# A change to a kernel

A Trainium2 kernel in raw Bass. Each change is traced through the code before it is run; then its result is given, and at the end why.

## The inputs

From the reference program:

~~~python
D_MODEL = 1024
BATCH = 1
SEQ = 512
DEPTH = 2
GRID_W = 64
EPS = 1e-6
Q_BLOCK = 128
ROPE_THETA = 10000.0
NEG_INF = -1e30
N_GROUPS = 4
GROUP_WIDTH = D_MODEL // N_GROUPS
MIX_WIDTH = N_GROUPS * GROUP_WIDTH
D_FF = 256 * ((8 * D_MODEL // 3 + 255) // 256)
NA_HEAD_DIM = 64
NA_HEADS = GROUP_WIDTH // NA_HEAD_DIM
NA_KH = 8
NA_KW = 16
MLA_HEADS = 4
MLA_V = GROUP_WIDTH // MLA_HEADS
MLA_NOPE = 64
MLA_ROPE = 32
MLA_Q_RANK = D_MODEL // 4
MLA_KV_RANK = D_MODEL // 8
DIFF_HEADS = 4
DIFF_V = GROUP_WIDTH // DIFF_HEADS
DIFF_QK = DIFF_V // 2
GQA_HEADS = 4
GQA_KV_HEADS = 2
GQA_DIM = GROUP_WIDTH // GQA_HEADS
T5_BUCKETS = 32
T5_MAX_DIST = 128
A_IN = 3 * NA_HEADS * NA_HEAD_DIM
B_IN = MLA_Q_RANK + MLA_KV_RANK + MLA_ROPE
C_IN = 3 * DIFF_HEADS * DIFF_V
D_IN = (GQA_HEADS + 2 * GQA_KV_HEADS) * GQA_DIM
IN_WIDTH = A_IN + B_IN + C_IN + D_IN
IN_SPLITS = [A_IN, A_IN + B_IN, A_IN + B_IN + C_IN]
DEPTH_2 = 1
D_MIX = D_MODEL
D_GROUP = D_MIX // 4
HEAD_DIM = 64
def setup_inputs(seed=0):
    out = dict(first_inputs(seed))
    for name, value in second_inputs(seed + 1).items():
        if name != "x":
            out[name + "_2"] = value
    return out
def setup_inputs(seed=0):
    import zlib
    import numpy as np
    out = dict(_drawn_inputs(seed))
    spreads = {}
    factors = {'na_q_norm': 2.801,
     'na_k_norm': 3.006,
     'mla_q_lat_norm': 3.06,
     'mla_q_norm': 3.273,
     'mla_k_norm': 2.911,
     'diff_q_norm': 3.804,
     'diff_k_norm': 3.815,
     'gqa_q_norm': 3.039,
     'b_forget_2': 46.28,
     'rwkv_w2_2': 8.0,
     'rwkv_a0_2': 4.501,
     'rwkv_a2_2': 4.441,
     'rwkv_ln_g_2': 5.867,
     'rwkv_ln_b_2': 8.0,
     'lru_conv_b_2': 4.053,
     'lru_b_a_2': 64.0,
     'lru_b_x_2': 50.524}
    for name, (base, spread) in spreads.items():
        noise = np.random.default_rng([zlib.crc32(name.encode()), seed]).standard_normal(out[name].shape)
        drawn = base * np.exp(spread * noise) if base else spread * noise
        out[name] = jnp.asarray(drawn.astype(out[name].dtype))
    for name, factor in factors.items():
        out[name] = (out[name] * factor).astype(out[name].dtype)
    return out
~~~

## The kernel

This version passes the check below. Parts that the changes do not touch are left out, as marked.

~~~python
from contextlib import ExitStack
import numpy as np
import concourse.bass as bass
from concourse import mybir
F32 = mybir.dt.float32
F32R = mybir.dt.float32r
ALU = mybir.AluOpType
ACT = mybir.ActivationFunctionType
AX = mybir.AxisListType
P = 128
D = 1024
S = 512
DEPTH = 2
GRID_W = 64
EPS = 1e-6
NEG = -1e30
G = D // 4
F = 256 * ((8 * D // 3 + 255) // 256)
KD = D // P
KF = F // P
T = S // P
HEADS = 4
HD = G // HEADS
NA_KH, NA_KW = 8, 16
# ... lines 25 to 45 left out
assert sum(w for _, w in IN_CHUNKS) == IN_W and G == PW == Q_RANK
# ... lines 47 to 68 left out
NA_M = 2 * NA_KH - 2
def attention_pairs():
    tiles = range(T)
# ... lines 72 to 77 left out
    rest, last = diff[2 * T:], list(mla)
# ... lines 79 to 103 left out
TURNS = ([("na", t, None) for t in range(T)] + [("lat", t, None) for t in range(T)] +
# ... lines 105 to 107 left out
TURNS.sort(key=lambda x: -1 if x[2] is None else x[2])
# ... lines 109 to 118 left out
def nth(step, first, every, n):
    k, rest = divmod(step - first, every)
# ... lines 121 to 126 left out
def turn_bank(n):
    kind, j, _ = TURNS[n]
# ... lines 129 to 131 left out
RW_LORA = 32
# ... lines 133 to 135 left out
FORGET = 4 * G
SB_AT = FORGET + HEADS
RW_AT = SB_AT + 4 * G
LORA_AT = RW_AT + 3 * G
RG_AT = LORA_AT + 2 * RW_LORA
# ... lines 141 to 155 stand in the diff
IN2_TOK = [m for m, x in enumerate(IN2_STEPS) if x[1] == "tok"]
IN2_FEAT = [m for m, x in enumerate(IN2_STEPS) if x[1] != "tok"]
# ... lines 158 to 163 stand in the diff
                  ("lru_conv_b_2", 2), ("lru_b_a_2", 2), ("lru_b_x_2", 2), ("lru_lambda_2", 2), ("b_forget_2", 1)):
    COLS2[_name] = sum(n for _, n in COLS2.values()), _n
N_COLS2 = sum(n for _, n in COLS2.values())
CHUNK = HD
N_CHUNK = S // CHUNK
LEVELS = 6
assert 1 << LEVELS == CHUNK
# ... lines 171 to 191 stand in the diff
def norm_at(l, j):
    return 1 + 3 * l + j
# ... lines 194 to 196 left out
def build_program(nc, A, out):
    ctx = ExitStack()
    with ctx:
# ... lines 200 to 206 left out
        def sem(name):
            return ctx.enter_context(nc.semaphore(name))
        xT = sb("xT", [P, KD, S])
        h_hi_at = place[0]
        h_hi = sb("h_hi", [P, KD, S], F32R)
        h_lo_at = place[0]
        h_lo = sb("h_lo", [P, KD, S], F32R)
        spare = sb("spare", [P, 4, S], F32, h_lo_at + 4 * (KD - 4) * S)
        wide_at = place[0]
        wide = sb("wide", [P, KF * S])
# ... lines 217 to 219 left out
        work = sb("work", [P, KF * S])
# ... lines 221 to 226 left out
        probs = sb("probs", [P, 2, S])
        probsT = sb("probsT", [P, 2, S])
# ... lines 229 to 262 left out
        mix_rows = mixed[:, :, :, :].rearrange("p a t n -> p (a t n)").rearrange("p (j s) -> p j s", j=4)
# ... lines 264 to 274 left out
        banks = ctx.enter_context(nc.psum_tensor("bank", [P, 8 * S], F32))
        bank = [banks[:, b * S:(b + 1) * S] for b in range(8)]
        def two_banks(b):
            return banks[:, b * S:(b + 2) * S].rearrange("p (j s) -> p j s", j=2)
        SCORE, TURNED, MIXED, MISC = 0, 2, 4, 6
# ... lines 280 to 374 left out
        t5_flat = t5_bias[:, :, :].rearrange("p h n -> p (h n)")
        na_flat = na_bias[:, :, :].rearrange("p h n -> p (h n)")
        def tiles(flat, j, n):
            return flat[:, j * S:(j + n) * S].rearrange("p (j s) -> p j s", j=n)
        def tokens(flat, j):
            return flat[:, j * S:(j + 2) * S].rearrange("p (t n) -> p t n", t=T)
        def small(name):
            a, n = SMALL[name]
            return na_flat[:, a:a + n]
        def col2(name, j=0, n=1, rows_=P):
            a = COLS2[name][0] + j
            return cols2[0:rows_, a:a + n]
        feat2 = tiles(wide, 0, KF)
        rw_raw = tiles(t5_flat, 0, 7)
        spare_hi = sb("spare_hi", [P, 4, S], F32, h_hi_at + 4 * 2 * S)
# ... lines 390 to 417 stand in the diff
        mix_flat = mixed[:, :, :, :].rearrange("p a t n -> p (a t n)")
# ... lines 419 to 426 left out
        small_loaded = sem("small_loaded")
        cols2_loaded = sem("cols2_loaded")
        in2_done = sem("in2_done")
        in2_tok = sem("in2_tok")
        in2_feat = sem("in2_feat")
        lru_hi = sem("lru_hi")
# ... lines 433 to 444 left out
        turn2 = sem("turn2")
        turn2_copied = sem("turn2_copied")
# ... lines 447 to 463 left out
        lru_done = sem("lru_done")
# ... lines 465 to 471 left out
        kk_root = sem("kk_root")
# ... lines 473 to 478 stand in the diff
        centred = sem("centred")
# ... lines 480 to 507 left out
        def parts(at, k, n, a=0):
# ... lines 509 to 624 left out
        def _(pe):
# ... lines 626 to 771 left out
            def attention(l):
                pe.wait_ge(proj_copied, at_layer(l, N_PROJ, N_PROJ))
                for step in range(N_STEPS):
# ... lines 775 to 786 left out
                    if 0 <= p < N_P:
                        single = PAIRS[p][0] == "diff"
                        if single:
                            pe.wait_ge(pair_ready, at_layer(l, len(DIFF), DIFF.index(p) + 1))
# ... lines 791 to 858 left out
            def project2():
# ... lines 860 to 865 stand in the diff
                        else:
                            pe.wait_ge(in2_feat, IN2_FEAT.index(m - 4) + 1)
# ... lines 868 to 871 left out
                    else:
                        last = product(bank[m % 4][:, :], w_parts(slot(DEPTH, n), KD, P if kind == "lora" else G,
                                                                  slice(t * P, (t + 1) * P)), h_parts(), KD, ready)
                    last.then_inc(in2_done, 1)
                    if m == 0:
# ... lines 877 to 882 stand in the diff
                        pe.wait_ge(turn2_copied, n - 2 - TURN2_RWKV + 1)
                    else:
                        m = n - 2 if n - 2 < TURN2_RWKV else n - 2 - 2 * T
                        pe.wait_ge(y_split, at_layer(DEPTH, 2 * len(MIXERS), m + 1))
                for j, part in enumerate(parts):
                    last = pe.transpose(bank[MISC + n % 2][:, j * P:(j + 1) * P], part, ident[:, :])
                last.then_inc(turn2, 1)
            def lru_gate_products(ct):
# ... lines 891 to 894 left out
                for g, name in enumerate(("w_a", "w_x")):
                    for par in range(2):
                        rows_ = slice(par * HD, (par + 1) * HD)
# ... lines 898 to 900 left out
            def rwkv_rates(ct):
# ... lines 902 to 907 left out
                for g in range(2):
                    rows_ = slice(g * RW_LORA, (g + 1) * RW_LORA)
# ... lines 910 to 912 left out
            def rwkv_key_sums():
                pe.wait_ge(kk_sq, 1)
                pe.wait_ge(rates_ready, 2)
# ... lines 916 to 931 stand in the diff
                    u = step
                    if u < N_FOX:
# ... lines 934 to 955 left out
                    if 0 <= u < N_FOX:
# ... lines 957 to 960 left out
                        for t in range(i + 1):
                            last = pe.matmul(bank[MIXED + u % 2][:, 0:P], probsT[:, u % 2, t * P:(t + 1) * P],
# ... lines 963 to 969 stand in the diff
                    if u < N_FOX:
# ... lines 971 to 975 left out
                        pe.matmul(bank[SCORE + u % 2][:, 0:n], feat2[b:b + HD, SQ_T + h // 2, i * P:(i + 1) * P],
                                  feat2[b:b + HD, SK_T + h // 2, 0:n], start=True, stop=True).then_inc(sb_scores, 1)
# ... lines 978 to 987 left out
                    if 0 <= u < N_FOX:
# ... lines 989 to 992 left out
                        else:
                            pe.wait_ge(fox_taken, N_FOX - 1 + u)
# ... lines 995 to 1004 left out
            def rwkv_turns(t):
                pe.wait_ge(rw_feats, 1)
# ... lines 1007 to 1027 stand in the diff
                        for half in range(2):
                            t0 = (2 * e + ci) * P + half * HD
                            cut, rows_ = slice(t0, t0 + HD), slice(half * HD, (half + 1) * HD)
                            for j, left in enumerate((rw_beta, rw_kappa)):
                                o = j * 2 * P + ci * P + pair * HD
                                for par in range(2):
                                    feat = slice(par * HD, (par + 1) * HD)
# ... lines 1035 to 1037 left out
            def halves(to, left, right):
                for z, unit in enumerate(UNITS):
                    for half in range(2):
                        rows_ = slice(half * HD, (half + 1) * HD)
                        last = pe.matmul(to[rows_, unit_cut(z)], left(rows_, z, *unit), right(rows_, z, *unit),
                                         start=True, stop=True)
                return last
            def rwkv_inverses():
# ... lines 1046 to 1052 stand in the diff
                    halves(bank[LEVEL_U[e]], lambda r, z, *_: level_T[r, e, unit_cut(z)], lambda r, *_: ident[r, r])\
                        .then_inc(level_u[e], 1)
                pe.wait_ge(centred, 1)
                pe.wait_ge(y_split, at_layer(DEPTH, 2 * len(MIXERS), 4))
                for e in range(2):
                    halves(bank[MISC + e],
                           lambda r, z, par, ci, pair: pairs_a[e][r, par, (4 + 2 * ci + pair) * HD:(5 + 2 * ci + pair) * HD],
                           lambda r, z, par, ci, pair: vc_tok[r, 2 * e + ci, unit_cut(2 * pair + par)]).then_inc(fromv_done, 1)
# ... lines 1061 to 1078 left out
                for e in range(2):
                    pe.wait_ge(inverse_ready[e], LEVELS)
                    for z, (par, ci, pair) in enumerate(UNITS):
                        for half in range(2):
                            rows_, o = slice(half * HD, (half + 1) * HD), unit_cut(2 * ci + pair)
# ... lines 1084 to 1088 left out
            def rwkv_out(c, h):
                e, ci, pair, par = c // 2, c % 2, h // 2, h % 2
                o, z = 2 * ci + pair, 4 * par + 2 * ci + pair
                sums = []
                for half in range(2):
                    rows_, g = slice(half * HD, (half + 1) * HD), 2 * c + half
# ... lines 1095 to 1106 left out
            def rwkv_states():
                for g in range(N_CHUNK):
                    c, half = divmod(g, 2)
                    e, ci = divmod(c, 2)
                    rows_ = slice(half * HD, (half + 1) * HD)
# ... lines 1112 to 1116 left out
                    if g:
                        pe.wait_ge(state_ready, g)
                        for par, pair, z, _ in units:
                            feat = slice(par * HD, (par + 1) * HD)
# ... lines 1121 to 1173 left out
        def _(act):
# ... lines 1175 to 1306 left out
            def turn_copy(l, n):
                kind, t, _ = TURNS[n]
                act.wait_ge(turned, at_layer(l, N_TURNED, n + 1))
                whole = bank[MISC + turn_bank(n)]
                if kind == "up":
                    a, w = ((MQ_AT, HEADS * QKD), (KV_AT, HEADS * P))[t % 2]
                    act.copy(proj[:, t // 2, a:a + w], whole[:, 0:w]).then_inc(up_copied, 1)
                    return
                b = whole[:, :].rearrange("p (j s) -> p j s", j=4)
                cut = slice(t * P, (t + 1) * P)
                if kind == "lat":
                    for j in range(2):
                        act.activation(lat_T[j][:, cut], b[:, j, :], ACT.Copy, scale=col("mla_q_lat_norm", j))
                    last = act.activation(lat_T[2][:, cut], b[:, 2, :], ACT.Copy, scale=col("mla_kv_lat_norm"))
                elif kind == "gqa":
                    last = act.copy(qk_T[:, GQ_T:GQ_T + 3, cut], b[:, 0:3, :])
                elif kind == "mla":
                    o = mk_tile(l) if t % 2 else MQ_T
                    last = act.copy(qk_T[0:QKD, o:o + HEADS, t // 2 * P:(t // 2 + 1) * P], b[0:QKD])
                else:
                    o = NA_T if kind == "na" else DF_T
                    act.activation(qk_T[:, o:o + 2, cut], b[:, 0:2, :], ACT.Copy, scale=col(kind + "_q_norm"))
                    last = act.activation(qk_T[:, o + 2:o + 4, cut], b[:, 2:4, :], ACT.Copy, scale=col(kind + "_k_norm"))
                last.then_inc(turn_copied, 1)
# ... lines 1331 to 1393 left out
            def forget_logs():
                act.wait_ge(forget_in, 1)
                act.activation(forget_abs, forget, ACT.Abs)
                act.drain()
                act.activation(forget_abs, forget_abs, ACT.Exp, scale=-1.0)
                act.drain()
                act.activation(forget_abs, forget_abs, ACT.Ln, bias=1.0).then_inc(forget_ln, 1)
            def project2():
                norm_root(norm_at(DEPTH - 1, NEXT_NORM), DEPTH - 1)
                act.wait_ge(diag_ready, spread_at(DEPTH - 1, NEXT_NORM) + 1)
                for m, (n, kind, at, t) in enumerate(IN2_STEPS):
                    act.wait_ge(in2_done, m + 1)
# ... lines 1406 to 1424 stand in the diff
                act.drain()
# ... lines 1426 to 1440 left out
            def lru_roots():
                act.wait_ge(lru_room, 1)
                for ct in range(2):
                    last = act.activation(lru_t[:, ct, :], lru_t[:, ct, :], ACT.Sqrt)
                last.then_inc(lru_root, 1)
# ... lines 1446 to 1452 stand in the diff
            def rwkv_sigmoids(ct):
# ... lines 1454 to 1457 left out
            def rwkv_key_root():
                act.wait_ge(kk_least, 1)
                inverse_root(rw_norm, rw_norm).then_inc(kk_root, 1)
            def rwkv_decays():
                act.wait_ge(decay_logs, 1)
# ... lines 1463 to 1478 stand in the diff
                    u = step
                    if u < N_FOX:
# ... lines 1481 to 1487 left out
                    if u >= 0:
                        n = (FOX_UNITS[u][1] + 1) * P
                        act.wait_ge(fox_turned, u + 1)
# ... lines 1491 to 1497 stand in the diff
                    if u < N_FOX:
# ... lines 1499 to 1509 left out
                    if 0 <= u < N_FOX:
# ... lines 1511 to 1514 left out
                        act.activation(probs[:, u % 2, 0:n], sb_rest[:, u % 2, 0:n], ACT.Exp).then_inc(sb_probs, 1)
                    u = step - 2
                    if u >= 0:
# ... lines 1518 to 1521 left out
                        act.copy(probsT[:, u % 2, 0:n], bank[TURNED + u % 2][:, 0:n]).then_inc(sb_T, 1)
                    beside_stick(step)
            def mixed_copies(m, k):
                for j in range(2):
                    act.wait_ge(turn2, m + j + 1)
                    act.copy(h_hi[:, k + j, :], bank[MISC + (m + j) % 2][:, :]).then_inc(y_hi_ready, 1)
            def beside_stick(step):
# ... lines 1529 to 1531 left out
                if t is not None:
                    for j, (x, y) in enumerate(((v_tok, alpha_tok), (beta_tok, kappa_tok))):
                        m = TURN2_RWKV + 2 * t + j
                        act.wait_ge(turn2, m + 1)
                        act.copy(x[:, t, :], bank[MISC + m % 2][:, 0:G])
                        act.copy(y[:, t, :], bank[MISC + m % 2][:, G:2 * G]).then_inc(turn2_copied, 1)
            def out_root(t):
                act.wait_ge(y_done, t + 1)
                act.activation(y_sq, bank[RW_Y[t % 2]][:, 0:G], ACT.Square).then_inc(yn_sq, 1)
                act.wait_ge(yn_mean, t + 1)
                inverse_root(gn_rs[:, t, :], gn_ms[:, t, :]).then_inc(yn_root, 1)
            def rwkv():
                for e in range(2):
                    act.wait_ge(fromv_done, e + 1)
                    act.copy(from_v[:, e, :], bank[MISC + e][:, :]).then_inc(fromv_ready, 1)
                for v in range(1, LEVELS):
                    for e in range(2):
                        act.wait_ge(level_u[e], v + 1)
                        act.copy(level_U[:, e, :], bank[LEVEL_U[e]][:, :]).then_inc(level_u_ready[e], 1)
# ... lines 1551 to 1558 left out
                    out_root(t)
# ... lines 1560 to 1567 stand in the diff
            mixed_copies(TURN2_STICK, 2)
            rwkv()
# ... lines 1570 to 1578 left out
        def _(dve):
# ... lines 1580 to 1598 left out
            def second_part(first, k, x):
                dve.wait_ge(h_hi_ready, first + k + 1)
                dve.tensor_tensor(h_lo[:, k, :], x, h_hi[:, k, :].bitcast(F32), ALU.subtract).then_inc(h_ready, 1)
# ... lines 1602 to 1617 left out
            def mean_of_squares(n):
                dve.wait_ge(ssq_ready, n + 1)
                dve.tensor_scalar(mean_sq[:, :], bank[MISC][:, 0:T], 1.0 / D, EPS, ALU.mult, ALU.add).then_inc(mean_ready, 1)
# ... lines 1621 to 1643 left out
            def norm_out(l):
                for k in range(KD):
                    last = dve.scalar_tensor_tensor(xT[:, k, :], xT[:, k, :], col("final_norm", k), rstd_in,
                                                    ALU.mult, ALU.mult)
                last.then_inc(x_ready, 1)
                dve.drain()
            def final_tile(k):
# ... lines 1651 to 1657 left out
                for j in (0, 1) if k == 1 else (k,):
                    dve.tensor_scalar(xT[:, j, :], xT[:, j, :], col2("final_g_2", j), None, ALU.mult).then_inc(y_scaled, 1)
# ... lines 1660 to 2046 left out
            for l in range(DEPTH):
# ... lines 2048 to 2050 left out
                attention(l)
                mix_out(l)
# ... lines 2053 to 2058 stand in the diff
                dve.drain()
                dve.tensor_tensor_scan(forget_cum, forget_abs, forget, 0.0, ALU.mult, ALU.add)
# ... lines 2061 to 2068 stand in the diff
                        scale = HD ** -0.5 if at in (FQ_T, SQ_T) else 1.0
                        last = dve.scalar_tensor_tensor(feat2[:, at + t, :], b[:, :], scale, rstd, ALU.mult, ALU.mult)
                    elif kind == "rw":
                        last = dve.tensor_tensor(rw_raw[:, at + t, :], b[:, :], rstd, ALU.mult)
                    elif kind == "lora":
                        n_ = 2 * RW_LORA
                        dve.tensor_tensor(rw_raw[0:n_, at, :], b[0:n_, :], rstd[0:n_, :], ALU.mult)
                        last = dve.tensor_tensor(forget, b[n_:n_ + HEADS, :], rstd[n_:n_ + HEADS, :], ALU.mult)
# ... lines 2077 to 2088 stand in the diff
                    dve.tensor_tensor(h_lo[:, k + j, :], bank[MISC + j][:, :], h_hi[:, k + j, :].bitcast(F32), ALU.subtract)\
                        .then_inc(y_split, 1)
            def forget_cum_sums():
                dve.memset(ones_wide, 1.0)
                dve.drain()
                dve.wait_ge(small_loaded, 16 * 9)
                for h in range(HEADS):
                    dve.tensor_scalar(cum_sel[:, h, :], forget_cum, ident[0:HEADS, h:h + 1], None, ALU.mult)
                    dve.tensor_scalar(cum_neg[:, h, :], forget_cum, ident[0:HEADS, h:h + 1], -1.0, ALU.mult, ALU.mult)\
                        .then_inc(cum_ready, 1)
            def lru_conv_of(ct):
                x, xc = feat2[:, LX_T + ct, :], lru_xc[:, ct, :]
                dve.tensor_scalar(xc, x, col2("lru_conv_w_2", (CONV_W - 1) * 2 + ct), col2("lru_conv_b_2", ct),
                                  ALU.mult, ALU.add)
                for back in range(1, CONV_W):
                    dve.drain()
                    dve.scalar_tensor_tensor(xc[:, back:], x[:, :S - back], col2("lru_conv_w_2", (CONV_W - 1 - back) * 2 + ct),
                                             xc[:, back:], ALU.mult, ALU.add)
                if ct:
                    dve.drain()
                    dve.nop().then_inc(lru_conv, 1)
                    dve.tensor_copy(lru_sp[:, 0:2], col2("lru_lambda_2", 0, 2)).then_inc(lru_lam, 1)
# ... lines 2111 to 2131 left out
            def lru_scan():
# ... lines 2133 to 2136 left out
                for ct in range(2):
                    dve.tensor_tensor_scan(lru_e[:, ct, :], lru_a[:, ct, :], lru_i[:, ct, :], 0.0, ALU.mult, ALU.add)
# ... lines 2139 to 2157 stand in the diff
            def rwkv_key_squares():
                for ct in range(2):
                    dve.tensor_scalar(rw_kk[:, ct, :], rw_k[:, ct, :], col2("rwkv_k_k_2", ct), None, ALU.mult)
                dve.drain()
                dve.tensor_tensor(rw_norm, rw_kk, rw_kk, ALU.mult).then_inc(kk_sq, 1)
            def rwkv_key_least():
                dve.wait_ge(kk_ss, 1)
                for ct in range(2):
                    last = dve.tensor_scalar(rw_norm[:, ct, :], bank[MISC + ct][:, :], 1e-12, None, ALU.max)
# ... lines 2167 to 2172 stand in the diff
                    dve.tensor_tensor_scan(rw_cum[:, ct, :], small("chunk_keep"), rw_ld[:, ct, :], 0.0, ALU.mult, ALU.add)
                dve.drain()
                dve.tensor_tensor(rw_prev, rw_cum, rw_ld, ALU.subtract)
                dve.drain()
                dve.nop().then_inc(decay_logs, 1)
            def rwkv_keys():
# ... lines 2179 to 2183 left out
            def rwkv_beta():
                dve.wait_ge(kk_root, 1)
                dve.tensor_tensor(rw_kk, rw_kk, rw_norm, ALU.mult)
# ... lines 2187 to 2219 stand in the diff
                    u = step
                    if u < N_FOX:
# ... lines 2222 to 2230 left out
                    if u >= 0:
                        h, i = FOX_UNITS[u]
                        dve.wait_ge(fox_probs, u + 1)
                        dve.reciprocal(share[:, u % 4:u % 4 + 1], total[:, u % 4:u % 4 + 1])
                        dve.drain()
# ... lines 2236 to 2242 stand in the diff
                mean = seg_ms[:, 0, 0:T * HEADS]
                dve.tensor_reduce(mean, v, AX.X, ALU.add)
# ... lines 2245 to 2247 left out
                dve.tensor_tensor(vc_tok.rearrange("p t (h n) -> p (t h) n", h=HEADS), v,
                                  mean.unsqueeze(2).to_broadcast([P, T * HEADS, HD]), ALU.subtract).then_inc(centred, 1)
            def gate(y, at):
                dve.drain()
                dve.wait_ge(in2_tok, len(IN2_TOK))
                dve.tensor_tensor(y, y, tok2[:, :, at:at + G], ALU.mult).then_inc(gated, 1)
            def stick():
                for step in range(N_FOX + 3):
                    u = step
                    if u < N_FOX:
# ... lines 2258 to 2260 left out
                        keep, rest, log = sb_keep[:, u % 2, :], sb_rest[:, u % 2, :], sb_log[:, u % 2, :]
# ... lines 2262 to 2273 left out
                        dve.tensor_tensor(rest[:, cut], rest[:, cut], small("strict_add"), ALU.add).then_inc(sb_logit, 1)
                    u = step - 3
                    if u >= 0:
                        h, i = FOX_UNITS[u]
                        dve.wait_ge(sb_mix, u + 1)
                        dve.tensor_copy(mixed[:, 1, i, h * HD:(h + 1) * HD], bank[MIXED + u % 2][:, h % 2 * HD:(h % 2 + 1) * HD])\
# ... lines 2280 to 2291 stand in the diff
                v, gate_ = v_tok[:, t, :], tok2[:, t, TOK_RG:TOK_RG + G]
# ... lines 2293 to 2295 left out
                    dve.tensor_tensor(v, v, small("ln_b"), ALU.add)
# ... lines 2297 to 2299 left out
                    dve.tensor_tensor(gate_, gate_, small("ln_g"), ALU.mult)
# ... lines 2301 to 2360 left out
            def rwkv_states():
                for g in range(N_CHUNK):
                    c, half = divmod(g, 2)
                    e, ci = divmod(c, 2)
                    rows_ = slice(half * HD, (half + 1) * HD)
# ... lines 2366 to 2404 left out
            dve.wait_ge(cols2_loaded, 16)
# ... lines 2406 to 2411 stand in the diff
            gate(mixed[:, 1], TOK_SG)
# ... lines 2413 to 2424 left out
def small_tables():
# ... lines 2426 to 2428 left out
    feat = np.arange(G)
# ... lines 2430 to 2503 left out
~~~

## The check

Each version is built for the chip and then run in the instruction-level simulator with its race detector on. The run must end, and the outputs must be finite and agree with the reference within bounds. A version can fail by a data race, a semaphore race, a deadlock, NaN or inf, wrong values, a read of memory that it has not written, or a refusal by the build. The simulator fills memory that was never written with NaN and refuses most reads of bytes that still belong to an earlier tile. The race detector takes semaphore waits and drains, with what follows from them, as order. Queue order serves between TensorE's matmuls and transposes, except in the row-tile case below; on another engine it does not order a compute instruction's write after an earlier compute instruction's read, whatever the distance. It also counts as data races, when nothing orders them, two engines on one PSUM bank and 32-partition quadrant, reads included; two matmuls from different row tiles of one tiling mode into one bank and quadrant; and two Pool instructions in which different Q7 cores both read or both write the same 16 partitions, the cores being counted from each operand's start partition. A wait on an engine's compute instruction covers its earlier compute instructions. Most reads of SBUF or PSUM bytes last written under another tensor's name are refused, padding included.

## Change 1, to the kernel above

~~~diff
--- before.py
+++ after.py
@@ -141,15 +141,15 @@
 LX_AT = RG_AT + G
 LG_AT = LX_AT + G
 IN2_W = LG_AT + G
-IN2_PANELS = ([[(a, G)] for a in (LG_AT, LX_AT, 3 * G, SB_AT + 3 * G, RG_AT)] + [[(a * G, G)] for a in range(3)] +
-              [[(SB_AT + a * G, G)] for a in range(3)] + [[(LORA_AT, 2 * RW_LORA), (FORGET, P - 2 * RW_LORA)]] +
-              [[(RW_AT + a * G, G)] for a in range(3)])
+IN2_PANELS = ([[(LX_AT, G)], [(LG_AT, G)], [(RW_AT, G)], [(RW_AT + G, G)],
+               [(LORA_AT, 2 * RW_LORA), (FORGET, P - 2 * RW_LORA)], [(RW_AT + 2 * G, G)]] +
+              [[(a, G)] for a in (0, G, SB_AT, SB_AT + G, 2 * G, 3 * G, SB_AT + 2 * G, SB_AT + 3 * G, RG_AT)])
 PAN2_OUT = len(IN2_PANELS)
 TOK_V, TOK_FG, TOK_SV, TOK_SG, TOK_RG = (j * G for j in range(5))
 FQ_T, FK_T, SQ_T, SK_T, LX_T, LG_T = 10, 12, 14, 16, 18, 20
-IN2_KINDS = [("feat", LG_T), ("feat", LX_T), ("tok", TOK_FG), ("tok", TOK_SG), ("tok", TOK_RG),
-             ("feat", FQ_T), ("feat", FK_T), ("tok", TOK_V), ("feat", SQ_T), ("feat", SK_T), ("tok", TOK_SV),
-             ("lora", 6), ("rw", 0), ("rw", 2), ("rw", 4)]
+IN2_KINDS = [("feat", LX_T), ("feat", LG_T), ("rw", 0), ("rw", 2), ("lora", 6), ("rw", 4),
+             ("feat", FQ_T), ("feat", FK_T), ("feat", SQ_T), ("feat", SK_T), ("tok", TOK_V), ("tok", TOK_FG),
+             ("tok", TOK_SV), ("tok", TOK_SG), ("tok", TOK_RG)]
 IN2_STEPS = [(n, kind, at, t) for n, (kind, at) in enumerate(IN2_KINDS)
              for t in range({"tok": T, "lora": 1}.get(kind, 2))]
 N_IN2 = len(IN2_STEPS)
@@ -158,6 +158,8 @@
 GATES_T = TOK_FG, TOK_SG, TOK_RG
 LAST_GATE = max(m for m, x in enumerate(IN2_STEPS) if x[1] == "tok" and x[2] in GATES_T)
 LORA_STEP = next(m for m, x in enumerate(IN2_STEPS) if x[1] == "lora")
+def in2_step(kind, at, t=1):
+    return next(m for m, x in enumerate(IN2_STEPS) if x[1:] == (kind, at, t))
 COLS2 = {}
 for _name, _n in (("final_g_2", KD), ("rwkv_mu_2", 7), ("rwkv_w0_2", 2), ("rwkv_a0_2", 2),
                   ("rwkv_k_k_2", 2), ("rwkv_k_a_2", 2), ("rwkv_r_k_2", 2), ("lru_conv_w_2", 2 * CONV_W),
@@ -171,21 +173,25 @@
 SMALL = {}
 for _name, _n in (("levels", LEVELS * CHUNK), ("strict_T", CHUNK), ("incl_T", CHUNK), ("eye", CHUNK), ("causal_add", P), ("strict_add", P),
                   ("strict_mul", P), ("head_ones", P), ("head_sel", 2 * HEADS), ("chunk_keep", S),
-                  ("ln_g", G), ("ln_b", G), ("lora_w", G), ("w_a", P), ("w_x", P)):
+                  ("ln_g", G), ("ln_b", G), ("lora_w", G), ("w_a", P), ("w_x", P), ("forget_cum", S)):
     SMALL[_name] = sum(n for _, n in SMALL.values()), _n
 N_SMALL_CONST = SMALL["ln_g"][0]
-assert sum(SMALL["w_x"]) <= HEADS * NA_M * GRID_W
+assert sum(SMALL["forget_cum"]) <= HEADS * NA_M * GRID_W
 FOX_UNITS = [(h, i) for h in range(HEADS) for i in range(T)]
 N_FOX = len(FOX_UNITS)
 TURN2_FOX, TURN2_RWKV = 0, 2
 TURN2_STICK = TURN2_RWKV + 2 * T
 TURN2_OUT = TURN2_STICK + 2
-BESIDE_STICK = {"fox": 1, "rwkv": 4, "bonus": 4 + 2 * T}
-BESIDE = {"conv": 0, "softplus": 2, "gates": (2, 4), "sigmoids": (3, 5), "shift": 2, "log_a": 6, "exps": 7, "room": 8,
-          "root": 9, "scan": 10, "lru_hi": 11, "lru_lo": 12,
-          "tanh": 6, "rates": (7, 9), "rate_sigmoids": (8, 10), "key_squares": 11, "key_sums": 12, "key_least": 13,
-          "key_root": 14, "decay_logs": 14, "decay_exps": 15, "key": 15, "beta": 16, "features": 17}
-assert BESIDE["features"] < N_FOX + 2
+BESIDE_STICK = {"fox": 1, "rwkv": 4, "centre": 5 + 2 * T}
+X_STEP, R_STEP, K_STEP, V_STEP = in2_step("feat", LX_T), in2_step("rw", 0), in2_step("rw", 2), in2_step("rw", 4)
+PE_BESIDE = {"gates": (R_STEP, R_STEP + 1), "rates": (V_STEP, V_STEP + 1), "key_sums": V_STEP + 2, "bonus": V_STEP + 9}
+ACT_BESIDE = {"softplus": X_STEP + 3, "sigmoids": (R_STEP, R_STEP + 1), "exps": LORA_STEP, "tanh": LORA_STEP + 1,
+              "root": V_STEP, "rate_sigmoids": (V_STEP, V_STEP + 1), "key_root": V_STEP + 3, "forget": V_STEP + 3,
+              "decay_exps": V_STEP + 4}
+DVE_BESIDE = {"conv": (X_STEP + 1, X_STEP + 2), "shift": {R_STEP: (0, 1), K_STEP: (2, 3), LORA_STEP: (6,), V_STEP: (4, 5)},
+              "log_a": K_STEP, "key_squares": LORA_STEP + 1, "room": LORA_STEP + 1, "scan": V_STEP + 1, "key_least": V_STEP + 2,
+              "decay_logs": V_STEP + 3, "forget": V_STEP + 4, "key": V_STEP + 4, "beta": V_STEP + 5, "bonus": V_STEP + 6,
+              "features": V_STEP + 7, "bonus_out": V_STEP + 10, "norm_out": in2_step("tok", TOK_FG)}
 def at_layer(l, per_layer, n):
     return l * per_layer + n
 MIX_NORM, FFN2_NORM, NEXT_NORM = 0, 1, 2
@@ -390,28 +396,29 @@
         spare_lo = sb("spare_lo", [P, 4, S], F32, h_lo_at + 4 * 2 * S)
         late_hi = sb("late_hi", [P, 2, S], F32, h_hi_at + 4 * 6 * S)
         cum_sel, cum_neg = spare_hi[0:HEADS], spare_lo[0:HEADS]
-        forget = work[0:HEADS, 18 * S:19 * S]
-        forget_abs = work[0:HEADS, 19 * S:20 * S]
-        forget_cum = work[0:HEADS, 20 * S:21 * S]
+        forget, forget_abs = mix_rows[0:HEADS, 0, :], mix_rows[0:HEADS, 1, :]
+        forget_cum = small("forget_cum")[0:HEADS]
         ones_wide = work[:, 6 * S:7 * S]
         sb_log, sb_keep, sb_rest = spare_hi[:, 0:2], spare_hi[:, 2:4], spare_lo[:, 0:2]
-        lru_xc, lru_r, lru_i = (tiles(work, 2 * j, 2) for j in range(3))
-        lru_a, lru_t, lru_e = tiles(work, 16, 2), tiles(work, 20, 2), lru_xc
+        lru_xc, lru_r, lru_a = tiles(wide, SQ_T, 2), tiles(wide, SK_T, 2), tiles(wide, FK_T, 2)
+        lru_i, lru_t, lru_e = tiles(wide, 0, 2), tiles(wide, 2, 2), lru_xc
+        lru_y = tiles(wide, LX_T, 2)
         lru_sp = lam
-        rw_mix = tiles(work, 7, 7)
-        rw_r, rw_k, rw_v, rw_lora = rw_mix[:, 0:2], rw_mix[:, 2:4], rw_mix[:, 4:6], rw_mix[:, 6, :]
-        rw_ld, rw_cum, rw_a, rw_kk = (tiles(work, 14 + 2 * j, 2) for j in range(4))
-        rw_inv, rw_prev, rw_dec = (tiles(work, 2 * j, 2) for j in range(3))
-        rw_alpha, rw_beta, rw_kappa = (tiles(t5_flat, 2 * j, 2) for j in range(3))
-        rw_norm = rw_kappa
-        rw_bonus, rw_key = rw_cum, rw_ld
-        rw_rho = [tiles(work, 18 + 2 * par, 2) for par in range(2)]
+        rw_r, rw_k, rw_v, rw_lora = rw_raw[:, 0:2], rw_raw[:, 2:4], rw_raw[:, 4:6], rw_raw[:, 6, :]
+        shifted = tiles(wide, FQ_T, 2)
+        rw_ld, rw_a, rw_kk = (tiles(work, 16 + 2 * j, 2) for j in range(3))
+        rw_cum, rw_prev = probs[:, :, :], probsT[:, :, :]
+        rw_norm, rw_inv, rw_dec = (tiles(wide, 4 + 2 * j, 2) for j in range(3))
+        rw_key = rw_kappa = rw_ld
+        rw_beta, rw_alpha = rw_a, rw_kk
+        rw_bonus = rw_norm
+        rw_rho = [rw_r, rw_k]
         tail = t5_flat[:, 6 * S:6 * S + 2 * N_CHUNK].rearrange("p (j g) -> p j g", j=2)
         bonus = t5_flat[:, 6 * S + 2 * N_CHUNK:6 * S + 2 * N_CHUNK + T * HEADS].rearrange("p (t h) -> p t h", t=T)
         alpha_tok, beta_tok, kappa_tok, y_tok = (tokens(work, j) for j in (4, 0, 9, 16))
         v_tok, vc_tok = tokens(wide, LX_T), tokens(wide, LG_T)
         pairs_a = [wide[:, (FQ_T + 2 * e) * S:(FQ_T + 2 * e + 2) * S].rearrange("p (a n) -> p a n", a=2) for e in range(2)]
-        pairs_r = [tiles(work, 2, 2), tiles(t5_flat, 0, 2)]
+        pairs_r = [tiles(work, 2, 2), tiles(work, 18, 2)]
         inverse, inverse_T = probs, probsT
         level_T, level_U = tiles(wide, SQ_T, 2), tiles(wide, SK_T, 2)
         from_v, w_T, u_tok, sa_tok = tiles(work, 6, 2), level_T, level_U, inverse
@@ -473,6 +480,7 @@
         decay_logs = sem("decay_logs")
         decay_exps = sem("decay_exps")
         rw_feats = sem("rw_feats")
+        bonus_ready = sem("bonus_ready")
         bonus_done = sem("bonus_done")
         bonus_taken = sem("bonus_taken")
         tok_copied = sem("tok_copied")
@@ -860,6 +868,8 @@
                 for m, (n, kind, at, t) in enumerate(IN2_STEPS):
                     if t == 0:
                         split(DEPTH, n)
+                    if m == PE_BESIDE["gates"][0]:
+                        pe.wait_ge(small_loaded, 16 * 9)
                     if m >= 4:
                         if m - 4 in IN2_TOK:
                             pe.wait_ge(in2_tok, IN2_TOK.index(m - 4) + 1)
@@ -877,6 +887,7 @@
                         sums_of_squares(norm_at(DEPTH - 1, NEXT_NORM), DEPTH - 1)
                     if m == 2:
                         spread_roots(spread_at(DEPTH - 1, NEXT_NORM), True)
+                    beside_project(m)
             def turn_tokens(n, parts):
                 if n >= 2:
                     if TURN2_RWKV <= n - 2 < TURN2_STICK:
@@ -916,16 +927,24 @@
                 for ct in range(2):
                     last = pe.matmul(bank[MISC + ct][:, :], small("head_ones"), rw_norm[:, ct, :], start=True, stop=True)
                 last.then_inc(kk_ss, 1)
-            def beside_fox(step):
+            def rwkv_bonus():
+                pe.wait_ge(bonus_ready, 1)
+                for t in range(T):
+                    for ct in range(2):
+                        last = pe.matmul(bank[MISC][:, t * HEADS:(t + 1) * HEADS], rw_bonus[:, ct, t * P:(t + 1) * P],
+                                         small("head_sel")[:, ct * HEADS:(ct + 1) * HEADS], start=(ct == 0), stop=(ct == 1))
+                last.then_inc(bonus_done, 1)
+            def beside_project(m):
                 for ct in range(2):
-                    if step == BESIDE["gates"][ct]:
+                    if m == PE_BESIDE["gates"][ct]:
                         lru_gate_products(ct)
-                    if step == BESIDE["rates"][ct]:
+                    if m == PE_BESIDE["rates"][ct]:
                         rwkv_rates(ct)
-                if step == BESIDE["key_sums"]:
+                if m == PE_BESIDE["key_sums"]:
                     rwkv_key_sums()
+                if m == PE_BESIDE["bonus"]:
+                    rwkv_bonus()
             def fox():
-                pe.wait_ge(small_loaded, 16 * 9)
                 pe.wait_ge(in2_tok, len(IN2_TOK))
                 pe.wait_ge(in2_feat, len(IN2_FEAT))
                 for step in range(N_FOX + 2):
@@ -963,7 +982,6 @@
                                              tok2[:, t, TOK_V + h // 2 * P:TOK_V + (h // 2 + 1) * P], start=(t == 0),
                                              stop=(t == i))
                         last.then_inc(fox_mix, 1)
-                    beside_fox(step)
             def stick():
                 for step in range(N_FOX + 3):
                     u = step
@@ -1007,21 +1025,12 @@
                 cut, m = slice(t * P, (t + 1) * P), TURN2_RWKV + 2 * t
                 turn_tokens(m, [rw_v[:, 0, cut], rw_v[:, 1, cut], rw_alpha[:, 0, cut], rw_alpha[:, 1, cut]])
                 turn_tokens(m + 1, [rw_beta[:, 0, cut], rw_beta[:, 1, cut], rw_kappa[:, 0, cut], rw_kappa[:, 1, cut]])
-            def rwkv_bonus():
-                pe.wait_ge(turn2_copied, 2 * T)
-                for t in range(T):
-                    for ct in range(2):
-                        last = pe.matmul(bank[MISC][:, t * HEADS:(t + 1) * HEADS], rw_bonus[:, ct, t * P:(t + 1) * P],
-                                         small("head_sel")[:, ct * HEADS:(ct + 1) * HEADS], start=(ct == 0), stop=(ct == 1))
-                last.then_inc(bonus_done, 1)
             def beside_stick(step):
                 if step == BESIDE_STICK["fox"]:
                     turn_mixed(0, TURN2_FOX)
                 t = nth(step, BESIDE_STICK["rwkv"], 2, T)
                 if t is not None:
                     rwkv_turns(t)
-                if step == BESIDE_STICK["bonus"]:
-                    rwkv_bonus()
             def rwkv_pairs(e, right, b):
                 for ci in range(2):
                     for pair in range(2):
@@ -1046,7 +1055,6 @@
                 pe.wait_ge(tok_copied, 1)
                 for e in range(2):
                     rwkv_pairs(e, (rw_alpha, rw_alpha), 2 * e)
-                pe.wait_ge(bonus_taken, 1)
                 turn_mixed(1, TURN2_STICK)
                 for e in range(2):
                     pe.wait_ge(level_ready[e], 1)
@@ -1406,19 +1414,16 @@
                     if kind == "tok":
                         act.activation(tok2[:, t, at:at + G], bank[m % 4][:, 0:G], ACT.Silu if at in GATES_T else ACT.Copy,
                                        scale=rstd_tok[:, t:t + 1]).then_inc(in2_tok, 1)
-                    if kind == "feat" and at == LX_T and t == 1:
-                        act.wait_ge(in2_feat, 2)
+                    if kind == "feat" and at == LG_T and t == 1:
+                        act.wait_ge(in2_feat, 4)
                         for ct in range(2):
                             last = act.activation(feat2[:, LG_T + ct, :], feat2[:, LG_T + ct, :], ACT.Silu)
                         last.then_inc(gates_ready, 1)
                     if m == LAST_GATE:
                         act.preload_act_table_set("natural_log_exp_and_others")
-                    if m == LORA_STEP + 1:
-                        forget_logs()
                     if (m + 1 == N_IN2 or IN2_STEPS[m + 1][0] != n) and n + 2 < len(IN2_PANELS):
                         split(DEPTH, n + 2, in2_width(n + 2))
-            def turn_copy(n):
-                act.wait_ge(turn2, n + 1)
+                    beside_project(m)
             def lru_softplus():
                 act.wait_ge(lru_lam, 1)
                 act.activation(lru_sp[:, 2:4], lru_sp[:, 0:2], ACT.Abs)
@@ -1446,7 +1451,7 @@
             def lru_first_parts():
                 for ct in range(2):
                     act.wait_ge(lru_done, ct + 1)
-                    act.copy(h_hi[:, 6 + ct, :], lru_a[:, ct, :]).then_inc(lru_hi, 1)
+                    act.copy(h_hi[:, 6 + ct, :], lru_y[:, ct, :]).then_inc(lru_hi, 1)
             def rwkv_tanh():
                 act.wait_ge(rw_mixed, 1)
                 act.activation(rw_lora[0:RW_LORA, :], rw_lora[0:RW_LORA, :], ACT.Tanh).then_inc(lora_tanh, 1)
@@ -1463,16 +1468,16 @@
                 act.activation(rw_dec[:, :, :], rw_cum[:, :, :], ACT.Exp)
                 act.activation(rw_inv[:, :, :], rw_cum[:, :, :], ACT.Exp, scale=-1.0)
                 act.activation(rw_prev[:, :, :], rw_prev[:, :, :], ACT.Exp).then_inc(decay_exps, 1)
-            def beside_fox(step):
+            def beside_project(m):
                 for name, run in (("softplus", lru_softplus), ("exps", lru_exponentials), ("root", lru_roots),
-                                  ("lru_hi", lru_first_parts), ("tanh", rwkv_tanh), ("key_root", rwkv_key_root),
+                                  ("tanh", rwkv_tanh), ("forget", forget_logs), ("key_root", rwkv_key_root),
                                   ("decay_exps", rwkv_decays)):
-                    if step == BESIDE[name]:
+                    if m == ACT_BESIDE[name]:
                         run()
                 for ct in range(2):
-                    if step == BESIDE["sigmoids"][ct]:
+                    if m == ACT_BESIDE["sigmoids"][ct]:
                         lru_sigmoids(ct)
-                    if step == BESIDE["rate_sigmoids"][ct]:
+                    if m == ACT_BESIDE["rate_sigmoids"][ct]:
                         rwkv_sigmoids(ct)
             def fox():
                 for step in range(N_FOX + 1):
@@ -1491,7 +1496,6 @@
                         if u >= 2:
                             act.wait_ge(fox_mix, u - 1)
                         act.copy(probsT[:, u % 2, 0:n], bank[TURNED + u % 2][:, 0:n]).then_inc(fox_T, 1)
-                    beside_fox(step)
             def stick():
                 for step in range(N_FOX + 2):
                     u = step
@@ -1560,8 +1564,8 @@
                 split(DEPTH, PAN2_OUT + 1, PAN)
             act.wait_ge(cols2_loaded, 16)
             project2()
+            lru_first_parts()
             fox()
-            act.preload_act_table_set("natural_log_exp_and_others")
             stick()
             act.drain()
             act.nop().then_inc(tok_copied, 1)
@@ -2053,6 +2057,7 @@
                 ffn(l, 2)
             def forget_sums():
                 dve.wait_ge(forget_ln, 1)
+                dve.wait_ge(small_loaded, 16 * 9)
                 dve.scalar_tensor_tensor(forget, forget, 0.0, forget_abs, ALU.min, ALU.subtract)
                 dve.drain()
                 dve.memset(forget_abs, 1.0)
@@ -2061,8 +2066,6 @@
             def project2():
                 for m, (n, kind, at, t) in enumerate(IN2_STEPS):
                     b = bank[m % 4]
-                    if m == 4:
-                        norm_out(DEPTH - 1)
                     if kind != "tok":
                         dve.wait_ge(in2_done, m + 1)
                     if kind == "feat":
@@ -2077,12 +2080,11 @@
                     if m == LORA_STEP + 1:
                         dve.drain()
                         dve.tensor_scalar(forget, forget, col2("b_forget_2", rows_=HEADS), None, ALU.add).then_inc(forget_in, 1)
-                    if m == LORA_STEP + 3:
-                        forget_sums()
                     if kind != "tok":
                         last.then_inc(in2_feat, 1)
                     if (m + 1 == N_IN2 or IN2_STEPS[m + 1][0] != n) and n + 2 < len(IN2_PANELS):
                         split(DEPTH, n + 2, KD * sum(w for _, w in IN2_PANELS[n + 2]))
+                    beside_project(m)
             def mixed_parts(m, k):
                 for j in range(2):
                     dve.wait_ge(y_hi_ready, at_layer(DEPTH, 2 * len(MIXERS), m + j + 1))
@@ -2139,19 +2141,19 @@
                 dve.drain()
                 dve.wait_ge(gates_ready, 1)
                 for ct in range(2):
-                    dve.tensor_tensor(lru_a[:, ct, :], lru_e[:, ct, :], feat2[:, LG_T + ct, :], ALU.mult).then_inc(lru_done, 1)
+                    dve.tensor_tensor(lru_y[:, ct, :], lru_e[:, ct, :], feat2[:, LG_T + ct, :], ALU.mult).then_inc(lru_done, 1)
             def lru_second_parts():
                 for ct in range(2):
                     dve.wait_ge(lru_hi, ct + 1)
-                    dve.tensor_tensor(h_lo[:, 6 + ct, :], lru_a[:, ct, :], h_hi[:, 6 + ct, :].bitcast(F32), ALU.subtract)
+                    dve.tensor_tensor(h_lo[:, 6 + ct, :], lru_y[:, ct, :], h_hi[:, 6 + ct, :].bitcast(F32), ALU.subtract)
                 dve.drain()
             def rwkv_shift(j):
                 n = P if j < 6 else 2 * RW_LORA
-                x, m = rw_raw[0:n, j, :], rw_mix[0:n, j, :]
+                x, m = rw_raw[0:n, j, :], shifted[0:n, j % 2, :]
                 dve.tensor_tensor(m[:, 1:], x[:, :S - 1], x[:, 1:], ALU.subtract)
                 dve.tensor_scalar(m[:, 0:1], x[:, 0:1], -1.0, None, ALU.mult)
                 dve.drain()
-                dve.scalar_tensor_tensor(m, m, col2("rwkv_mu_2", j, rows_=n), x, ALU.mult, ALU.add)
+                dve.scalar_tensor_tensor(x, m, col2("rwkv_mu_2", j, rows_=n), x, ALU.mult, ALU.add)
                 if j == 6:
                     dve.drain()
                     dve.nop().then_inc(rw_mixed, 1)
@@ -2167,6 +2169,7 @@
                 last.then_inc(kk_least, 1)
             def rwkv_decay_logs():
                 dve.wait_ge(rates_ready, 2)
+                dve.wait_ge(small_loaded, 16 * 9)
                 dve.tensor_scalar(rw_ld, rw_ld, -float(np.exp(-0.5)), None, ALU.mult)
                 dve.drain()
                 for ct in range(2):
@@ -2187,33 +2190,42 @@
                 dve.drain()
                 dve.tensor_tensor(rw_beta, rw_kk, rw_a, ALU.mult)
                 dve.drain()
+            def rwkv_bonus():
+                for ct in range(2):
+                    last = dve.scalar_tensor_tensor(rw_bonus[:, ct, :], rw_r[:, ct, :], col2("rwkv_r_k_2", ct), rw_key[:, ct, :],
+                                                    ALU.mult, ALU.mult)
+                last.then_inc(bonus_ready, 1)
             def rwkv_features():
                 dve.wait_ge(decay_exps, 1)
-                for ct in range(2):
-                    dve.scalar_tensor_tensor(rw_bonus[:, ct, :], rw_r[:, ct, :], col2("rwkv_r_k_2", ct), rw_key[:, ct, :],
-                                             ALU.mult, ALU.mult)
                 dve.tensor_tensor(rw_alpha, rw_kk, rw_prev, ALU.mult)
                 dve.tensor_tensor(rw_beta, rw_beta, rw_inv, ALU.mult)
+                dve.tensor_copy(tail, rw_dec[:, :, CHUNK - 1::CHUNK])
+                dve.drain()
                 dve.tensor_tensor(rw_kappa, rw_key, rw_inv, ALU.mult)
-                dve.tensor_copy(tail, rw_dec[:, :, CHUNK - 1::CHUNK])
-                dve.drain()
-                for par in range(2):
-                    feat, rest = (slice(z * HD, (z + 1) * HD) for z in (par, 1 - par))
-                    dve.tensor_tensor(rw_rho[par][feat], rw_r[feat], rw_dec[feat], ALU.mult)
-                    dve.memset(rw_rho[par][rest], 0.0)
+                dve.tensor_tensor(rw_rho[1][HD:P], rw_r[HD:P], rw_dec[HD:P], ALU.mult)
+                dve.memset(rw_rho[1][0:HD], 0.0)
+                dve.drain()
+                dve.tensor_tensor(rw_rho[0][0:HD], rw_r[0:HD], rw_dec[0:HD], ALU.mult)
+                dve.memset(rw_rho[0][HD:P], 0.0)
                 dve.drain()
                 dve.nop().then_inc(rw_feats, 1)
-            def beside_fox(step):
-                if step - BESIDE["conv"] in (0, 1):
-                    lru_conv_of(step - BESIDE["conv"])
-                if 0 <= step - BESIDE["shift"] < 4:
-                    for j in range(2 * (step - BESIDE["shift"]), min(7, 2 * (step - BESIDE["shift"]) + 2)):
-                        rwkv_shift(j)
+            def bonus_out():
+                dve.wait_ge(bonus_done, 1)
+                dve.tensor_copy(bonus, bank[MISC][:, 0:T * HEADS].rearrange("p (t h) -> p t h", t=T))\
+                    .then_inc(bonus_taken, 1)
+            def beside_project(m):
+                dve.drain()
+                if m in DVE_BESIDE["conv"]:
+                    lru_conv_of(DVE_BESIDE["conv"].index(m))
+                for j in DVE_BESIDE["shift"].get(m, ()):
+                    rwkv_shift(j)
                 for name, run in (("log_a", lru_log_a), ("room", lru_input_room), ("scan", lru_scan),
-                                  ("lru_lo", lru_second_parts), ("key_squares", rwkv_key_squares),
-                                  ("key_least", rwkv_key_least), ("decay_logs", rwkv_decay_logs), ("key", rwkv_keys),
-                                  ("beta", rwkv_beta), ("features", rwkv_features)):
-                    if step == BESIDE[name]:
+                                  ("key_squares", rwkv_key_squares), ("key_least", rwkv_key_least),
+                                  ("decay_logs", rwkv_decay_logs), ("forget", forget_sums), ("key", rwkv_keys),
+                                  ("beta", rwkv_beta), ("bonus", rwkv_bonus), ("features", rwkv_features),
+                                  ("bonus_out", bonus_out), ("norm_out", lambda: norm_out(DEPTH - 1))):
+                    if m == DVE_BESIDE[name]:
+                        dve.drain()
                         run()
             def fox():
                 for step in range(N_FOX + 2):
@@ -2236,7 +2248,6 @@
                         dve.wait_ge(fox_mix, u + 1)
                         dve.tensor_scalar(mixed[:, 0, i, h * HD:(h + 1) * HD], bank[MIXED + u % 2][:, h % 2 * HD:(h % 2 + 1) * HD],
                                           share[:, u % 4:u % 4 + 1], None, ALU.mult).then_inc(fox_taken, 1)
-                    beside_fox(step)
             def centre_values():
                 dve.wait_ge(turn2_copied, 2 * T)
                 v = v_tok.rearrange("p t (h n) -> p (t h) n", h=HEADS)
@@ -2280,12 +2291,8 @@
                             .then_inc(sb_taken, 1)
                     if step == BESIDE_STICK["fox"] + 1:
                         mixed_parts(0, 0)
-                    if step == BESIDE_STICK["bonus"] + 2:
+                    if step == BESIDE_STICK["centre"]:
                         centre_values()
-                    if step == BESIDE_STICK["bonus"] + 1:
-                        dve.wait_ge(bonus_done, 1)
-                        dve.tensor_copy(bonus, bank[MISC][:, 0:T * HEADS].rearrange("p (t h) -> p t h", t=T))\
-                            .then_inc(bonus_taken, 1)
             def heads_of(x):
                 return x.rearrange("p (h n) -> p h n", h=HEADS)
             def out_room(t, half):
@@ -2406,6 +2413,7 @@
             norm_root(norm_at(DEPTH - 1, NEXT_NORM), spread_at(DEPTH - 1, NEXT_NORM), DEPTH - 1)
             project2()
             forget_cum_sums()
+            lru_second_parts()
             fox()
             gate(mixed[:, 0], TOK_FG)
             stick()
~~~

### Trace

1. Hunks in order.
- The panel tables are reordered: IN2_PANELS and IN2_KINDS now put LX, LG, rw, lora, rw first, then FQ, FK, SQ, SK, then five "tok" kinds.
- `in2_step` is new. SMALL gains "forget_cum". BESIDE is split into PE/ACT/DVE tables keyed on the projection step.
- Buffers move: forget to mix_rows; lru_* to wide tiles 0–3 and 12–19; rw_norm/inv/dec to wide 4–9; shifted to wide 10–11; ld/a/kk to work 16–21; cum/prev to probs/probsT; rho onto rw_r/rw_k; pairs_r[1] to work 18.
- Semaphore bonus_ready is new.
- PE: small_loaded waited early, `beside_project`, bonus moved, two waits removed.
- ACT: the gate Silu waits in2_feat 4; lru_y replaces lru_a; side work moves into project2; lru_first_parts runs before fox.
- DVE: forget_sums waits small_loaded; norm_out, shift, bonus and features are rewired; lru_second_parts runs after forget_cum_sums.

2. Step numbers. LX is m=0,1; LG 2,3; rw0 4,5; rw2 6,7; lora 8; rw4 9,10; FQ 11,12; FK 13,14; SQ 15,16; SK 17,18; TOK_V 19–22; TOK_FG 23–26; TOK_SV 27–30; TOK_SG 31–34; TOK_RG 35–38. N_IN2=39. X_STEP=1, R_STEP=5, K_STEP=7, LORA_STEP=8, V_STEP=10. Both permutations agree: panel 4 is (LORA, FORGET), matching ("lora", 6). Widths are consistent.

3. Does the new interleaving deadlock? PE gates run at m=5,6 after conv on DVE at m=2,3. ACT tanh (m=9) needs rw_mixed from DVE m=8. PE rates at m=10,11 need tanh. PE key_sums at m=12 need kk_sq (DVE m=9) and rates_ready 2 (ACT m=11); ACT m=11 needs in2_done 12, which PE has already given. DVE key_least (m=12) needs kk_ss from PE m=12. ACT key_root is m=13, DVE beta m=15. DVE decay_logs (13) precede ACT decay_exps (14), which precede features (17). The forget chain is forget_in DVE m=9, ACT 13, DVE 14. The bonus is DVE 16, PE 19, DVE 20. Each producer stands no later than its consumer, and in2_done is incremented before `beside_project(m)`. No cycle appears in the printed lines.

4. Is `shifted` (wide 10,11) safe against FQ? Shift(4) and shift(5) run after m=10. Shift(5) has a `dve.drain()` after shift(4)'s last read of tile 10, so the m=11 write of tile 10 is ordered. Tile 11 is written at m=12, after the drain that opens `beside_project(11)`.

5. The lru tiles. The scan at m=11 reads lru_a (12,13) and lru_e (14,15); FK is written at 13 and SQ at 15, with `beside_project` drains between. lru_y overwrites LX (18,19), last read by conv at m=3. The gate factor LG is Silu'd after in2_feat 4, which is DVE m=3. These close.

6. The tok2 writes against rw scratch. The base of tok2 is left out; taking it as wide 0 with row 5G=1280, TOK_V writes elements 0, 1280, 2560 and 3840 at m=19..22. The m=21 write falls in tile 5, rw_bonus, read by PE at m=19; ACT's in2_done 22 covers those matmuls. The m=22 write falls in tile 7, rw_inv, read by features at DVE m=17; the m=22 product waits on in2_feat of m=18, which follows features. That placement holds under the assumption.

7. In-place features. rw_kappa is rw_ld, rw_beta is rw_a, rw_alpha is rw_kk. Each is elementwise at the same index. rho[1] takes rw_k after the drain; rho[0] overwrites rw_r only after the second drain, since rho[1] reads `rw_r[HD:P]`. Slices start at 0 or 64 for both inputs. PE's bonus reads rw_bonus and not the key, so kappa overwriting the key does not touch it.

8. What orders the end of project2 on DVE? Lines: `if kind != "tok": dve.wait_ge(in2_done, m + 1)`. In the former order the last panels were ("rw", 4), so DVE waited for in2_done 39. Now the last non-tok step is m=18, so its last such wait is in2_done 19. For m=19..38 DVE does only splits, drains, `bonus_out` at m=20 (`dve.wait_ge(bonus_done, 1)`, PE at m=19, and the copy into bonus) and norm_out at m=24.

9. Could the splits supply the missing order? A split happens at a panel's last step if `n + 2 < len(IN2_PANELS)`, with 15 panels; the last is n=12, m=30, producing panel 14. Its slot waits are left out, but PE itself must wait for that split's output before products m=35..38, so the split cannot follow those products. At n=13 and n=14 no split occurs.

10. Next on DVE: `project2()` then `forget_cum_sums()`, adjacent. Its body is printed whole: memset ones_wide, drain, `dve.wait_ge(small_loaded, 16 * 9)`, then writes to `cum_sel[:, h, :]` and `cum_neg[:, h, :]`. PE has waited small_loaded already at m=5, so that wait says nothing about m=35..38.

11. Which bytes? `cum_sel, cum_neg = spare_hi[0:HEADS], spare_lo[0:HEADS]`, and spare_hi sits at `h_hi_at + 4 * 2 * S`: tiles 2–5 of h_hi, partitions 0–3. spare_lo covers tiles 2–5 of h_lo. The products of the second projection take `h_parts()` over KD=8 tiles; the lora/feature call shows it, and the tok call is left out, yet a token-major projection of the same normalised input has no other source. So PE at m=35..38 reads h_hi and h_lo tiles 2–5 on partitions 0–3 while DVE may write them.

12. Does any later wait rescue it? `dve.wait_ge(in2_tok, len(IN2_TOK))` is in `gate`, after fox. `lru_second_parts` waits lru_hi, which ACT gives only after its own in2_done 39, but it is placed after forget_cum_sums. PE fox waits order PE, not the DVE write after PE's read. The suspicion stands: a write after read across engines with no order. DVE is light in the tail and likely reaches it early, so values could be corrupted too.

13. The removed PE waits on turn2_copied and bonus_taken: DVE takes the bonus at m=20, before it does fox work, and PE's turn_mixed writes come after fox, which depends on later DVE increments. That closes.

14. Weighing: the schedule and tile reuse through m=22 hold. The fault is that the reordering made tok panels last, so DVE leaves project2 with in2_done known only through about m=30 and overwrites h_hi/h_lo under the last products. The race detector works from ordering, so it should report this on any schedule. Wrong values are a weaker alternative; a hidden wait inside the last split cannot help, by step 9. The forecast is a data race between DVE's cum_sel/cum_neg writes and PE's reads.

Verdict before the run: it fails with a data race (chance of passing: 8 in 100).

### Result

The version failed with a data race.

~~~text
RaceCondition: Single-core race (core 0)
WRITE(work_56) without proper synchronization with prior op READ(w_hi_57) which is PE instruction #11011, but this WRITE is only synchronized with PE instructions through #10950.
Prior Instruction I-8448 :  PE Matmult out=[dt.float32@bank_set+512:[[4096, 128], [1, 256]]] in=[dt.float32r@w_hi_57_set+3072:[[4096, 128], [1, 256]], dt.float32r@h_hi_50_set+2304:[[4096, 128], [1, 128]]] start_tensor_calc=False stop_tensor_calc=False tile_size=(128, 128) tile_position=(0, 0) 
Current Instruction I-16202 : DVE Memset out=[dt.float32@work_56_set+3072:[[11264, 128], [1, 512]]] mode=Const constant=1065353216 
~~~

## Trying a fix

Steps 8 to 10 found the missing order. `ones_wide` starts at 6 * 512 = 3072, the Memset's offset in `work_56`; PE #11011 is likely product m=33, reading `w_hi_57`. DVE knows PE only through #10950. One `in2_done` wait before the Memset also covers step 11's writes.

~~~diff
--- before.py
+++ after.py
@@ -2092,4 +2092,5 @@
                         .then_inc(y_split, 1)
             def forget_cum_sums():
+                dve.wait_ge(in2_done, N_IN2)
                 dve.memset(ones_wide, 1.0)
                 dve.drain()
~~~

`in2_done` reaches `N_IN2` = 39 with the last product, so the Memset, `cum_sel` and `cum_neg` all follow PE's reads of the weights and of h. No printed wait of PE before that product needs DVE work after `project2()`, so a deadlock is unlikely, and no space is added. The remaining risk is a later fault that the first one hid, in the moved buffers or the left-out fox lines. Chance of passing: 77 in 100.

The patched version passed the check.

The run confirms that ordering DVE behind all 39 products closes the race and deadlocks nothing in the check; the patched version was not run on a chip. The patch cures the fault and gives up only DVE's overlap with the last products. The end of DVE's `project2()` would serve too. PE #11011 is product m=33, after the last split: bank 1 and token tile 2 fit m=37 as well, but offset 3072 of `w_hi` lies in slot 1, and the panel of m=37 is in slot 0.

## Why change 1 failed

A write must be ordered after another engine's earlier reads of the same bytes; between engines the check takes semaphore waits and drains, with what follows from them, as that order. Before the change the last steps were "rw", so DVE itself waited for `in2_done` 39 before the memset. A chip is exposed too: the Trainium skill's architecture page calls unsynced concurrent access a real hazard, and the weights could become 1.0. That corruption was not run.

The trace in hindsight. Step 8 decided it, and step 10 found `small_loaded` no substitute. Step 14 names the race as "between DVE's cum_sel/cum_neg writes and PE's reads"; the reported pair is the earlier `ones_wide` memset against `w_hi`, which step 10 listed but did not test. Steps 10 and 11 are right about m=35..38 but look no further: if the last split, at m=30, waits only for its own slot, m=31..34 are open as well; its waits are left out. The `cum_sel`/`cum_neg` writes lacked the same wait, and the patched version orders them with the same line; as a separate report that is not run. Step 6 assumed the base of `tok2`, and step 11 inferred the token product's operands; the message confirms that it reads `h_hi`. The patched version, differing only by the wait, settles the doubts about deadlock and buffer reuse for the check.

To carry over. When a loop's steps are reordered and an engine waits only on some kinds of step, recount its last wait, then check every write after that wait, up to the next one that covers the other engine's remaining reads, scratch memsets included, against those reads.
